# A change to a kernel

A Trainium2 kernel in raw Bass. Each change is traced through the code before it is run; then its result is given, and at the end why.

## The inputs

From the reference program:

~~~python
D_MODEL = 1024
BATCH = 1
SEQ = 256
DEPTH = 2
CHUNK = 64
N_A_LAYERS = DEPTH // 2
N_B_LAYERS = DEPTH - N_A_LAYERS
EPS = 1e-6
MA_HEADS = 8
MA_QK = 64
MA_V = D_MODEL // MA_HEADS
MA_CONV = 4
MA_QK_COLS = 2 * MA_HEADS * MA_QK
MA_PROJ = MA_QK_COLS + 2 * D_MODEL + 2 * MA_HEADS
SB_HEADS = 16
SB_DIM = D_MODEL // SB_HEADS
SB_BLOCK = 128
PEER_HEADS = 8
PEER_NKEYS = 128
PEER_EXPERTS = PEER_NKEYS * PEER_NKEYS
PEER_QDIM = 256
PEER_TOPK = 16
PEER_BLOCK = 128
N_EVEN = (DEPTH + 1) // 2
N_ODD = DEPTH // 2
DIFF_HEADS = 4
DIFF_QK_DIM = 64
DIFF_V_DIM = 2 * DIFF_QK_DIM
ATTN_Q_BLOCK = 128
MOBA_HEADS = 4
MOBA_HEAD_DIM = 128
MOBA_BLOCK = 256
MOBA_TOPK = 3
MOBA_Q_CHUNK = 64
DIFF_QK_W = DIFF_HEADS * 2 * DIFF_QK_DIM
DIFF_V_W = DIFF_HEADS * DIFF_V_DIM
MOBA_W = MOBA_HEADS * MOBA_HEAD_DIM
HY_IN_W = 2 * DIFF_QK_W + DIFF_V_W + 3 * MOBA_W
HY_MIX_W = DIFF_V_W + MOBA_W
GLA_HEADS = 4
GLA_K_W = D_MODEL // 2
GLA_V_W = D_MODEL
GLA_DK = GLA_K_W // GLA_HEADS
LN_EPS = 1e-5
def setup_inputs(seed=0):
    out = dict(first_inputs(seed))
    for name, value in second_inputs(seed + 1).items():
        if name != "x":
            out[name + "_2"] = value
    return out
def setup_inputs(seed=0):
    import zlib
    import numpy as np
    out = dict(_drawn_inputs(seed))
    spreads = {}
    factors = {'ada_b': 3.009,
     'norm_mix_g': 5.918,
     'norm_ffn_g': 4.028,
     'ma_hnorm_g': 7.322,
     'kv_ada_b': 8.0,
     'kv_norm_g': 7.892,
     'k_norm_g': 8.0,
     'sb_q_norm_g': 8.0,
     'diff_lambda_2': 2.998,
     'diff_subln_2': 30.19,
     'gla_b_gate_2': 8.0,
     'gla_norm_2': 26.594}
    for name, (base, spread) in spreads.items():
        noise = np.random.default_rng([zlib.crc32(name.encode()), seed]).standard_normal(out[name].shape)
        drawn = base * np.exp(spread * noise) if base else spread * noise
        out[name] = jnp.asarray(drawn.astype(out[name].dtype))
    for name, factor in factors.items():
        out[name] = (out[name] * factor).astype(out[name].dtype)
    return out
~~~

## The kernel

This version passes the check below. Parts that the changes do not touch are left out, as marked.

~~~python
import numpy as np
import concourse.bass as bass
from concourse import mybir
from concourse.alu_op_type import AluOpType as ALU
from contextlib import ExitStack
D = 1024
T = 256
TB = T // 128
RING = 4
SPLITS = 3
EPS = 1e-6
LN_EPS = 1e-5
# ... lines 13 to 19 left out
FIRST = {}
SPLIT_BEFORE, SPLIT_AT, SPLIT_TILES = {}, {}, []
N_TILES = 0
for _name, _n in TILES:
    FIRST[_name] = N_TILES
    if not _name.startswith("ada"):
        SPLIT_BEFORE[_name] = len(SPLIT_TILES)
        for _t in range(N_TILES, N_TILES + _n):
            SPLIT_AT[_t] = len(SPLIT_TILES)
# ... lines 29 to 32 left out
def build(nc, io, out):
# ... lines 34 to 40 left out
    with ctx:
        def sem(name):
            return ctx.enter_context(nc.semaphore(name))
# ... lines 44 to 57 left out
        mods = nc.dram_tensor("mods", (14, D), fp32, kind="Internal").ap()
# ... lines 59 to 61 left out
        rows = arena[:, 8 * T:8 * T + 3 * D].rearrange("p (r n) -> p r n", r=3)
        tok = arena[:, 8 * T + 3 * D:8 * T + 5 * D].rearrange("p (a n) -> p a n", a=TB)
        COMMON = 8 * T + 5 * D
        SHIFT, SCALE, GAIN = range(3)
        HIGH, REST = 0, 1
# ... lines 67 to 81 left out
        class Chain:
            def __init__(self, eng, name):
                self.eng, self.sem, self.n = eng, sem(name), 0
            def __call__(self, *instructions):
# ... lines 86 to 88 left out
                self.eng.wait_ge(self.sem, self.n)
# ... lines 90 to 99 left out
        mod_stored = sem("mod_stored")
        rows_in = sem("rows_in")
        gate_in = sem("gate_in")
        x_half = sem("x_first_half_ready")
        x_ready = sem("x_ready")
# ... lines 105 to 109 left out
        src_ready = sem("src_ready")
# ... lines 111 to 113 left out
        split_ready = sem("weight_split_ready")
# ... lines 115 to 124 left out
            for n, (s_part, m_part) in enumerate(order):
                mm = pe.matmul(out_, stationary(s_part), moving(m_part), start=start and n == 0, stop=stop and n == 2,
                               skip_group_check=True)
            return mm
        def split_w(t):
            return wsplit[:, SPLIT_AT[t] % SPLITS]
        def high_act(t):
            act.wait_ge(tile_full[t % RING], 16 * (t // RING + 1))
            if SPLIT_AT[t] >= SPLITS:
                act.wait_ge(tiles_used, SPLIT_TILES[SPLIT_AT[t] - SPLITS] + 1)
            act.activation(split_w(t)[:, HIGH, :], ring[:, t % RING, :], ACT.Copy).then_inc(high_ready, 1)
        def highs_act(t0, n):
            for t in range(t0, t0 + n):
                high_act(t)
        def rests_pool(t0, n):
            for t in range(t0, t0 + n):
                pool.wait_ge(high_ready, SPLIT_AT[t] + 1)
                w = split_w(t)
                pool.tensor_tensor(w[:, REST, :], ring[:, t % RING, :], w[:, HIGH, :].bitcast(fp32), ALU.subtract).then_inc(split_ready, 1)
        def lin_rows(t0, bank):
            for c in range(8):
                t = t0 + c
                pe.wait_ge(split_ready, SPLIT_AT[t] + 1)
                w = split_w(t)
                for tb in range(TB):
                    for half in range(2):
                        mm = passes(ps[:, bank + 2 * tb + half, :], lambda part: hTsplit[:, part, c, tb * 128:(tb + 1) * 128],
                                    lambda part: w[:, part, half * 512:(half + 1) * 512], c == 0, c == 7)
                mm.then_inc(tiles_used, 1)
        def lin_cols(t, dst):
            pe.wait_ge(split_ready, SPLIT_AT[t] + 1)
            w = split_w(t)
            for c in range(8):
                mm = passes(dst, lambda part: w[:, part, c * 128:(c + 1) * 128], lambda part: hTsplit[:, part, c, :], c == 0, c == 7)
# ... lines 159 to 161 left out
        def gate_w_act(src):
            act.activation(gate_w(HIGH), src, ACT.Copy).then_inc(gate_w_high, 1)
        def gate_w_dve(n, src):
            dve.wait_ge(gate_w_high, n + 1)
            dve.tensor_tensor(gate_w(REST), src, gate_w(HIGH).bitcast(fp32), ALU.subtract).then_inc(gate_w_ready, 1)
        X_TURNS = {9: 4, 13: 5, 14: 6, 16: 7}
        def src_count(n):
            return 2 * (n - sum(m < n for m in X_TURNS))
        def turn_pe(n, src):
            for g in range(4):
                tb, cg = divmod(g, 2)
                if cg == 0 and n in X_TURNS:
                    pe.wait_ge(x_ready if tb else x_half, X_TURNS[n])
                elif cg == 0:
                    pe.wait_ge(src_ready, src_count(n) + tb + 1)
                if g == 0 and n >= 1:
                    pe.wait_ge(turned_out, 4 * n)
                for q in range(4):
                    c = 4 * cg + q
                    mm = pe.transpose(ps[:, 4 + g, q * 128:(q + 1) * 128], src[:, tb, c * 128:(c + 1) * 128], ident[:])
                mm.then_inc(turned, 1)
        def turn_act(n, dst=hTsplit[:, HIGH]):
            for g in range(4):
                tb, cg = divmod(g, 2)
                act.wait_ge(turned, 4 * n + g + 1)
                act.activation(dst[:, 4 * cg:4 * cg + 4, tb * 128:(tb + 1) * 128],
                               ps[:, 4 + g, :].rearrange("p (q t) -> p q t", q=4), ACT.Copy).then_inc(turned_out, 1)
        def turn_rest_dve(n):
            for g in range(4):
                tb, cg = divmod(g, 2)
                part = lambda k: hTsplit[:, k, 4 * cg:4 * cg + 4, tb * 128:(tb + 1) * 128]
                dve.wait_ge(turned_out, 4 * n + g + 1)
                dve.tensor_tensor(part(REST), ps[:, 4 + g, :].rearrange("p (q t) -> p q t", q=4), part(HIGH).bitcast(fp32),
                                  ALU.subtract).then_inc(x_split_ready, 1)
# ... lines 196 to 203 left out
        def std_act(k, n, src, dst):
            act.wait_ge(var_ready, k + 1)
            act.activation(dst, src, ACT.Sqrt).then_inc(std_ready, 1)
        def rms_act(k, k_sq, junk):
            act.activation(stat[:, 8:9], ident[:, 0:1], ACT.Sqrt)
            for tb in range(TB):
                if k:
                    act.wait_ge(x_ready if tb else x_half, k)
                act.activation(junk[:, tb], x[:, tb], ACT.Square, accum_out=ss[:, tb:tb + 1]).then_inc(squares_ready, 1)
            std_act(k_sq, 2, var, std)
        def rms_dve(k, k_sq, arrived, count, scale, gain):
            dve.wait_ge(squares_ready, 2 * (k + 1))
            dve.tensor_scalar(var, ss, 1.0 / D, EPS, ALU.mult, ALU.add).then_inc(var_ready, 1)
            dve.wait_ge(arrived, count)
            scale_dve(scale, gain)
            dve.wait_ge(std_ready, k_sq + 1)
            after_dve(dve.reciprocal(rstd, std))
        def scale_dve(scale, gain):
            after_dve(dve.scalar_tensor_tensor(out=scale, in0=scale, scalar=1.0, in1=gain, op0=ALU.add, op1=ALU.mult))
        def modulate_dve(dst, shift, scale):
            for tb in range(TB):
                after_dve(dve.scalar_tensor_tensor(out=dst[:, tb], in0=x[:, tb], scalar=rstd[:, tb:tb + 1], in1=scale,
                                                   op0=ALU.mult, op1=ALU.mult))
                dve.tensor_tensor(dst[:, tb], dst[:, tb], shift, ALU.add).then_inc(src_ready, 1)
        def gated_residual_dve(k, gate, tmp, done_tiles):
            dve.wait_ge(tiles_used, done_tiles)
            dve.wait_ge(gate_in, 16 * (k + 1))
            for tb in range(TB):
                y = ps[:, 2 * tb:2 * tb + 2, :].rearrange("p a b -> p (a b)")
                after_dve(dve.tensor_tensor(tmp[:, tb], y, gate, ALU.mult))
                dve.tensor_tensor(x[:, tb], x[:, tb], tmp[:, tb], ALU.add).then_inc(x_ready if tb else x_half, 1)
        def ln_act(k):
            for tb in range(TB):
                act.wait_ge(ln_var, 2 * k + tb + 1)
                act.activation(std[:, tb:tb + 1], var[:, tb:tb + 1], ACT.Sqrt).then_inc(ln_std, 1)
# ... lines 239 to 245 stand in the diff
                after_dve(dve.scalar_tensor_tensor(out=x[:, tb], in0=x[:, tb], scalar=ALPHA, in1=y, op0=ALU.mult, op1=ALU.add))
                after_dve(dve.bn_stats(bn[:, tb, 0, :], x[:, tb, 0:512]), dve.bn_stats(bn[:, tb, 1, :], x[:, tb, 512:1024]))
                after_dve(dve.bn_aggr(agg[:, tb], bn[:, tb].rearrange("p a b -> p (a b)")))
                dve.tensor_scalar(var[:, tb:tb + 1], agg[:, tb, 1:2], LN_EPS, None, ALU.add).then_inc(ln_var, 1)
                after_dve(dve.scalar_tensor_tensor(out=x[:, tb], in0=x[:, tb], scalar=agg[:, tb, 0:1], in1=g, op0=ALU.subtract, op1=ALU.mult))
                dve.wait_ge(ln_std, 2 * k + tb + 1)
                after_dve(dve.reciprocal(rstd[:, tb:tb + 1], std[:, tb:tb + 1]))
                dve.scalar_tensor_tensor(out=x[:, tb], in0=x[:, tb], scalar=rstd[:, tb:tb + 1], in1=b,
                                         op0=ALU.mult, op1=ALU.add).then_inc(x_ready if tb else x_half, 1)
        c_col = stat[:, 64:72]
        silu_c = stat[:, 72:80]
        def ada_tile(t, c, bank, i=0):
# ... lines 258 to 262 left out
        def ada_row_pe(t0, bank, i=0):
            for c in range(8):
                ada_tile(t0 + c, c, bank, i)
        def ada_row_act(row, t0, bank, i=0):
            act.wait_ge(tiles_used, i * 16 + (t0 + 8))
            if row:
                act.wait_ge(mod_stored, i * 32 + 16 * row)
# ... lines 270 to 282 left out
                pe.wait_ge(mod_row_ready, i * 2 + (5 + b))
                ada_row_pe(FIRST["ada_d"] + 8 * b, 2 * (b % 2), i)
            with pe.Fori(0, 2) as i:
                row(0, i)
                row(1, i)
            row(4, 0)
        def ada_d_act():
            with act.Fori(0, 2) as i:
                for b in range(2):
                    ada_row_act(6 + b, FIRST["ada_d"] + 8 * b, 2 * b, i)
            ada_row_act(10, FIRST["ada_d"] + 32, 0)
        def ada_pool(first_row, n_rows):
# ... lines 295 to 312 stand in the diff
            pool.dma_start(dst, mods[row, :].partition_broadcast(128)).then_inc(gate_in, 16)
        PAIRS = 6
        def split_wait(before, p, i):
            pe.wait_ge(split_ready, i * (2 * PAIRS) + (before + p + 1))
        def dense_pe(t0, n, before, jbefore):
            def up(j, p, i, wait):
                split_wait(before, p, i)
                if wait:
                    pe.wait_ge(activated_ready, i * PAIRS + (jbefore + j - 2))
                w = wsplit[:, (before + p) % SPLITS]
                for c in range(8):
                    mm = passes(ps[:, 4 + j % 3, 0:T], lambda part: w[:, part, c * 128:(c + 1) * 128], lambda part: hTsplit[:, part, c, :],
# ... lines 325 to 346 left out
        def dense_act(t0, n, before, jbefore, func):
            def high(p, i):
                t = t0 + p
                act.wait_ge(tile_full[t % RING], i * (16 * 2 * PAIRS // RING) + 16 * (t // RING + 1))
                act.wait_ge(tiles_used, i * (2 * PAIRS) + (t0 + p - SPLITS + 1))
                act.activation(wsplit[:, (before + p) % SPLITS, HIGH, :], ring[:, t % RING, :], ACT.Copy).then_inc(high_ready, 1)
            def activate(j, p, i, wait):
                act.wait_ge(tiles_used, i * (2 * PAIRS) + (t0 + p + 1))
# ... lines 355 to 375 left out
        def dense_dve(t0, n, before, jbefore, factor):
            def rest(p, i):
                t = t0 + p
                dve.wait_ge(high_ready, i * (2 * PAIRS) + (before + p + 1))
                w = wsplit[:, (before + p) % SPLITS]
                dve.tensor_tensor(w[:, REST, :], ring[:, t % RING, :], w[:, HIGH, :].bitcast(fp32), ALU.subtract).then_inc(split_ready, 1)
# ... lines 382 to 385 left out
            def hidden_top(j, p, i, wait):
                dve.wait_ge(product_ready, i * PAIRS + (jbefore + j + 1))
                if wait:
                    dve.wait_ge(tiles_used, i * (2 * PAIRS) + (t0 + p + 1))
# ... lines 390 to 402 left out
            dve.wait_ge(split_ready, before + SPLITS)
# ... lines 404 to 427 left out
        ml_par, ml_gates, ml_fabs, ml_exp, ml_ln, ml_msum, ml_nm_ready = (sem("mlstm_" + s) for s in (
            "params_in", "gates_done", "f_abs_ready", "f_exp_ready", "f_ln_ready", "m_sum_ready", "exp_m_ready"))
# ... lines 430 to 435 left out
        def mlstm_pool():
# ... lines 437 to 439 left out
            for dst, src in ((ml_wg, io["ml_wg"]), (ml_bif, io["ml_bif"]), (ml_conv_w, io["ml_conv_w"]), (ml_mask, io["ml_mask"]),
                             (ml_sel, io["ml_sel"]), (ml_hnorm, io["ml_hnorm"].partition_broadcast(128))):
                pool.dma_start(dst, src).then_inc(ml_par, 16)
        def mlstm_pe():
# ... lines 444 to 462 left out
            for n, src in enumerate((ml_u, ml_nm)):
                for tb in range(TB):
                    at = 8 * (2 * n + tb)
                    mm = pe.transpose(ps[:, 0, at:at + 8], src[:, tb * 128:(tb + 1) * 128], ident[0:8, 0:8])
# ... lines 467 to 497 left out
        def mlstm_act():
# ... lines 499 to 503 left out
            turn_act(0)
            highs_act(ML_T, 3)
# ... lines 506 to 515 left out
            highs_act(ML_T + 11, 8)
# ... lines 517 to 520 left out
            highs_act(ML_T + 19, 5)
# ... lines 522 to 546 left out
            highs_act(FIRST["mlstm_out"], 3)
            std_act(1, 16, ml_stat[:, 1], ml_stat[:, 2])
            turn_act(1)
            highs_act(FIRST["mlstm_out"] + 3, 5)
        def mlstm_dve():
            rms_dve(0, 0, rows_in, 16 * 3, rows[:, SCALE], rows[:, GAIN])
            modulate_dve(tok, rows[:, SHIFT], rows[:, SCALE])
            dve.wait_ge(ml_par, 16 * 6)
            gate_w_dve(0, ml_wg)
            turn_rest_dve(0)
# ... lines 557 to 617 left out
            for tb in range(TB):
                r = ml_stat[:, 3, 8 * tb:8 * tb + 8].unsqueeze(2).broadcast_to([128, 8, 128])
                dve.tensor_tensor(ml_hh[:, tb], ml_hh[:, tb], r, ALU.mult).then_inc(src_ready, 1)
            turn_rest_dve(1)
# ... lines 622 to 639 left out
        (pr_par, pr_q_out, pr_scored, pr_s_out, pr_topped, pr_chosen, pr_exp_in, pr_exp, pr_cols_t, pr_cols_out, pr_onehots,
         pr_built, pr_routed, pr_staged, pr_onehots_j, pr_act_staged, pr_distance, pr_onehots_act) = (sem("peer_" + s) for s in (
             "params_in", "q_out", "scored", "scores_out", "topped", "chosen", "exp_in_ready", "exp_ready", "cols_turned",
             "cols_out", "onehots_ready", "routing_built", "routing_out", "places_staged", "onehots_j_ready", "places_staged_act", "distance_ready", "onehots_act_ready"))
        def peer_pool(l):
            pool.wait_ge(x_ready, 2 * l + 1)
# ... lines 646 to 649 left out
        def onehots_free(eng, l, a, i, first):
            if not first or a >= 4:
                eng.wait_ge(pr_built, i * 8 + (128 * l + a - 3))
# ... lines 653 to 669 left out
        def peer_gate_pool(l):
            pool.wait_ge(pr_built, 128 * (l + 1))
            load_gate(2 * l + 1, edge_b)
        def peer_pe(l, turn, tq, t0):
# ... lines 674 to 700 left out
            for n, src in enumerate((pr_sel[:, 0], pr_sel[:, 1], pr_g.rearrange("p a h k -> p a (h k)"))):
                for tb in range(TB):
                    at = 256 * (n % 2) + 128 * tb
                    mm = pe.transpose(ps[:, 6 + n // 2, at:at + 128], src[:, tb, :], ident[:])
# ... lines 705 to 724 left out
            dense_pe(t0, 128, SPLIT_BEFORE[f"peer{l}"], 128 * l)
        def peer_act(l, turn, k_sq, tq, t0):
            rms_act(2 * l + 1, k_sq, tok)
            highs_act(tq, 2)
            if l == 0:
                ada_row_act(5, FIRST["ada_c"], 4)
            turn_act(turn)
# ... lines 732 to 751 left out
            highs_act(t0, SPLITS)
# ... lines 753 to 774 left out
                act.wait_ge(pr_act_staged, i + (16 * l + 1))
                onehots_act(2, i, first)
                if not first:
                    routing_out(3, i, True)
                routing_out(0, i)
                onehots_act(7, i, first)
                routing_out(1, i)
                routing_out(2, i)
            act.wait_ge(pr_cols_out, 2 * (l + 1))
            turn(0, True)
            with act.Fori(1, 16) as i:
                turn(i, False)
# ... lines 787 to 793 stand in the diff
            def both(f):
                after_dve(*[f(tb) for tb in range(TB)])
            def top16(src, spare, val, idx):
                both(lambda tb: dve.max(val(tb)[:, 0:8], src(tb)))
                both(lambda tb: dve.max_index(idx(tb)[:, 0:8], val(tb)[:, 0:8], src(tb)))
                both(lambda tb: dve.match_replace(spare(tb), val(tb)[:, 0:8], src(tb), -3.0e38))
                both(lambda tb: dve.max(val(tb)[:, 8:16], spare(tb)))
                both(lambda tb: dve.max_index(idx(tb)[:, 8:16], val(tb)[:, 8:16], spare(tb)))
            for s in range(16):
                dve.wait_ge(pr_s_out, 16 * l + s + 1)
                top16(lambda tb: pr_s[:, s % 2, tb], lambda tb: pr_s2[:, tb], lambda tb: pr_val[:, tb, s], lambda tb: pr_idx[:, tb, s])
                dve.memset(stat[:, 253:254], 0.0).then_inc(pr_topped, 1)
# ... lines 806 to 833 left out
            dve.wait_ge(mod_stored, 16 * (14 if l else 11))
# ... lines 835 to 850 left out
                if isinstance(i, int):
                    return routing[:, :, j]
                return routing[:, :, bass.ds(i * PAIRS + j, 1)].rearrange("p t a -> p (t a)")
            dense_dve(t0, 128, SPLIT_BEFORE[f"peer{l}"], 128 * l, weights)
            gated_residual_dve(2 * l + 1, edge_b, tok, t0 + 256)
        sb = Place()
        sb_kvtok = sb(TB, D)
        sb_rows = sb(3, D)
        sb_kg, sb_qg, sb_neg, sb_bias, sb_tri, sb_one = sb(64), sb(64), sb(384), sb(384), sb(128), sb(128)
        sb_k, sb_q, sb_v, sb_sq = sb(TB, D), sb(TB, D), sb(TB, D), sb(TB, D)
        sb_kT, sb_qT = sb(8, T), sb(8, T)
        sb_abs, sb_sp, sb_lm, sb_ca, sb_a = sb(2, 384), sb(2, 384), sb(2, 384), sb(2, 384), sb(2, 384)
# ... lines 863 to 870 stand in the diff
            pool.wait_ge(x_ready, 2)
# ... lines 872 to 881 stand in the diff
            turn_pe(3, sb_kvtok)
            turned_split(3)
            lin_rows(SB_T, 0)
            lin_rows(SB_T + 8, 4)
            pe.wait_ge(sb_ev, 4)
            turn_pe(4, tok)
            ada_row_pe(FIRST["ada_f"], 0)
            pe.wait_ge(mod_row_ready, 13)
            turned_split(4)
            lin_rows(FIRST["sb_q"], 0)
            turn_pe(5, sb_k)
            turn_pe(6, sb_q)
            pe.wait_ge(sb_ev, 6)
            turned_all(6)
            pe.wait_ge(sb_par, 16 * 6)
# ... lines 897 to 899 left out
            def z(h):
                k, q = half(h)
                if h >= 2:
                    pe.wait_ge(sb_lm_r, h - 1)
                pe.matmul(ps[:, h % 2, 0:T], k[:, 0:128], q, start=True, stop=True)
                pe.matmul(ps[:, h % 2, T:384], k[:, 128:T], q[:, 128:T], start=True, stop=True).then_inc(sb_z, 1)
            def cumsum(h):
                k, q = half(h)
                pe.wait_ge(sb_lm_r, h + 1)
                if h >= 2:
                    pe.wait_ge(sb_ca_r, h - 1)
# ... lines 911 to 915 left out
                pe.matmul(o[:, T:384], sb_tri, lm[:, T:384], start=False, stop=True).then_inc(sb_cum, 1)
            def values(h):
                pe.wait_ge(sb_a_r, h + 1)
# ... lines 919 to 922 left out
                pe.matmul(ps[:, 6 + b, at:at + 64], a[:, T:384], v[:, 1], start=False, stop=True).then_inc(sb_pv, 1)
# ... lines 924 to 926 left out
                if g < 7:
                    z(2 * g + 2)
                    z(2 * g + 3)
                cumsum(2 * g)
                cumsum(2 * g + 1)
                for h in (2 * g - 2, 2 * g - 1):
                    if h >= 0:
                        values(h)
            values(14)
            values(15)
            turn_pe(7, sb_out)
            turned_split(7)
# ... lines 939 to 944 stand in the diff
            highs_act(SB_T + 2, 9)
            def out_of_psum(dst, bank, used):
                act.wait_ge(tiles_used, used)
                for tb in range(TB):
                    act.activation(dst[:, tb], ps[:, bank + 2 * tb:bank + 2 * tb + 2, :].rearrange("p a b -> p (a b)"), ACT.Copy).then_inc(sb_ev, 1)
            out_of_psum(sb_k, 0, SB_T + 8)
            highs_act(SB_T + 11, 5)
            out_of_psum(sb_v, 4, SB_T + 16)
            turn_act(4)
            highs_act(FIRST["sb_q"], 2)
            ada_row_act(12, FIRST["ada_f"], 0)
            highs_act(FIRST["sb_q"] + 2, 6)
            out_of_psum(sb_q, 0, FIRST["sb_q"] + 8)
            std_act(4, 64, sb_stat[:, 1], sb_stat[:, 2])
            turn_act(5, sb_kT)
            turn_act(6, sb_qT)
            def softplus(heads):
                for h in heads:
                    act.wait_ge(sb_z, h + 1)
                    if h >= 2:
                        act.wait_ge(sb_lm_r, h - 1)
                    act.activation(sb_abs[:, h % 2], ps[:, h % 2, 0:384], ACT.Abs).then_inc(sb_az, 1)
                for h in heads:
                    act.wait_ge(sb_az, h + 1)
                    act.activation(sb_abs[:, h % 2], sb_abs[:, h % 2], ACT.Exp, scale=-1.0).then_inc(sb_exp, 1)
                for h in heads:
                    act.wait_ge(sb_exp, h + 1)
                    act.activation(sb_abs[:, h % 2], sb_abs[:, h % 2], ACT.Ln, bias=1.0).then_inc(sb_l, 1)
            def part(h):
                act.wait_ge(sb_ca_r, h + 1)
                if h >= 2:
                    act.wait_ge(sb_pv, h - 1)
                act.activation(sb_a[:, h % 2], sb_ca[:, h % 2], ACT.Exp).then_inc(sb_a_r, 1)
            for g in range(8):
                softplus((2 * g, 2 * g + 1))
                for h in (2 * g - 2, 2 * g - 1):
                    if h >= 0:
                        part(h)
            part(14)
            part(15)
            highs_act(FIRST["sb_out"], 3)
            act.wait_ge(sb_pv, 16)
            for tb in range(TB):
                act.activation(sb_out[:, tb], ps[:, 4 + 2 * tb:6 + 2 * tb, :].rearrange("p a b -> p (a b)"), ACT.Copy).then_inc(src_ready, 1)
            turn_act(7)
            highs_act(FIRST["sb_out"] + 3, 5)
# ... lines 991 to 997 stand in the diff
            dve.wait_ge(sb_par, 16 * 6)
            after_dve(dve.tensor_scalar(sb_qg, sb_qg, 0.125, None, ALU.mult))
            for n, (src, seen) in enumerate(((sb_k, 0), (sb_q, 4))):
                for tb in range(TB):
                    dve.wait_ge(sb_ev, seen + tb + 1)
                    after_dve(dve.tensor_tensor(sb_sq[:, tb], src[:, tb], src[:, tb], ALU.mult))
                    after_dve(dve.tensor_reduce(sb_stat[:, 0, 32 * n + 16 * tb:32 * n + 16 * tb + 16],
                                                sb_sq[:, tb].rearrange("p (h v) -> p h v", h=16), AX.X, ALU.add))
                if n == 0:
                    turn_rest_dve(4)
            dve.tensor_scalar(sb_stat[:, 1], sb_stat[:, 0], 1.0 / 64, EPS, ALU.mult, ALU.add).then_inc(var_ready, 1)
            dve.wait_ge(std_ready, 5)
            after_dve(dve.reciprocal(sb_stat[:, 3], sb_stat[:, 2]))
            for n, (src, gain) in enumerate(((sb_k, sb_kg), (sb_q, sb_qg))):
                for tb in range(TB):
                    v = src[:, tb].rearrange("p (h v) -> p h v", h=16)
                    r = sb_stat[:, 3, 32 * n + 16 * tb:32 * n + 16 * tb + 16].unsqueeze(2).broadcast_to([128, 16, 64])
                    after_dve(dve.tensor_tensor(v, v, r, ALU.mult))
                    dve.tensor_tensor(v, v, gain.unsqueeze(1).broadcast_to([128, 16, 64]), ALU.mult).then_inc(src_ready, 1)
            def log1m(h):
                dve.wait_ge(sb_l, h + 1)
                after_dve(dve.scalar_tensor_tensor(out=sb_sp[:, h % 2], in0=ps[:, h % 2, 0:384], scalar=0.0, in1=sb_abs[:, h % 2],
                                                   op0=ALU.max, op1=ALU.add))
                if h >= 2:
                    dve.wait_ge(sb_cum, h - 1)
                dve.tensor_tensor(sb_lm[:, h % 2], sb_sp[:, h % 2], sb_neg, ALU.mult).then_inc(sb_lm_r, 1)
            def log_part(h):
                dve.wait_ge(sb_cum, h + 1)
                if h >= 2:
                    dve.wait_ge(sb_a_r, h - 1)
                dve.scalar_tensor_tensor(out=sb_ca[:, h % 2], in0=ps[:, 2 + h % 2, 0:384], scalar=0.0, in1=sb_bias,
                                         op0=ALU.min, op1=ALU.add).then_inc(sb_ca_r, 1)
# ... lines 1030 to 1034 left out
            turn_rest_dve(7)
            gated_residual_dve(2, sb_gate, tok, FIRST["sb_out"] + 8)
# ... lines 1037 to 1040 left out
        hy_cd, hy_sd, hy_cm, hy_sm = hy(TB, 32), hy(TB, 32), hy(TB, 64), hy(TB, 64)
        hy_mask, hy_subln, hy_lam = hy(384), hy(128), hy(4, 64)
        hy_lp, hy_l2 = hy(2, 64), hy(8)
        hy_s, hy_p, hy_w, hy_wT = hy(4, 384), hy(4, 384), hy(2, 384), hy(2, 384)
        hy_u = hy(2, 384)
        hy_nm, hy_sum, hy_r = hy(4, 4), hy(4, 2), hy(4, 2)
        hy_o, hy_sq = hy(TB, D), hy(TB, 512)
        hy_stat = hy(4, TB * 4)
        (hy_par, hy_ev, hy_lam_in, hy_lam_r, hy_sc, hy_nm_r, hy_p_r, hy_w_r, hy_t_d, hy_t_r, hy_pv, hy_o_r, hy_r_r) = (sem("hy_" + s) for s in (
            "params_in", "proj_out", "lambda_in", "lambda_exp", "scores_done", "neg_max_ready", "p_ready", "w_ready", "w_turned",
            "w_turned_out", "pv_done", "o_ready", "rsum_ready"))
        HY_T = FIRST["hy"]
# ... lines 1053 to 1064 stand in the diff
            lin_rows(HY_T, 0)
            lin_rows(HY_T + 8, 4)
            pe.wait_ge(hy_ev, 2)
            lin_rows(HY_T + 16, 0)
            pe.wait_ge(hy_ev, 6)
            turn_pe(10, hy_ropd)
            turn_pe(11, hy_ropm)
            turned_all(11)
            def scores(u):
                kind, h, n = UNITS[u]
                for m in range(n):
                    i = MAP_AT[u, m]
# ... lines 1077 to 1103 left out
            scores(0)
            scores(1)
            for u in range(8):
                if u < 6:
                    scores(u + 2)
                turn(u)
                if u:
                    values(u - 1)
            values(7)
            turn_pe(12, hy_o)
            turned_split(12)
            lin_rows(HY_T + 24, 0)
# ... lines 1116 to 1121 stand in the diff
                act.wait_ge(tiles_used, HY_T + 8 * n + 8)
                for tb in range(TB):
                    bank = 4 * (n % 2) + 2 * tb
                    act.activation(hy_h[:, tb, D * n:D * n + D], ps[:, bank:bank + 2, :].rearrange("p a b -> p (a b)"), ACT.Copy).then_inc(hy_ev, 1)
            turn_act(10, hy_qkT[:, 0:8])
            turn_act(11, hy_qkT[:, 8:16])
            act.wait_ge(hy_lam_in, 1)
            act.activation(hy_l2[:, 2:4], hy_l2[:, 0:2], ACT.Exp).then_inc(hy_lam_r, 1)
            def soft(u):
                kind, h, n = UNITS[u]
                scale = 64 ** -0.5 if kind == "d" else 128 ** -0.5
                for m in range(n):
# ... lines 1134 to 1167 left out
            highs_act(HY_T + 24, 3)
            turn_act(12)
            highs_act(HY_T + 27, 5)
            highs_act(FIRST["mlp0"], SPLITS)
            ln_act(0)
        def hy_dve():
            turn_rest_dve(9)
            dve.wait_ge(hy_par, 16 * 7)
# ... lines 1176 to 1179 left out
            def rope(src, dst, cos, sin, n, half):
                v = src.rearrange("p (n a f) -> p n a f", n=n, a=2)
                o = dst.rearrange("p (n a f) -> p n a f", n=n, a=2)
# ... lines 1183 to 1190 left out
            for tb in range(TB):
                last = rope(hy_h[:, tb, 0:1024], hy_ropd[:, tb], hy_cd[:, tb], hy_sd[:, tb], 16, 32)
                last.then_inc(src_ready, 1)
                dve.wait_ge(src_ready, src_count(10) + tb + 1)
            dve.wait_ge(hy_ev, 6)
            for tb in range(TB):
                last = rope(hy_h[:, tb, 1536:2560], hy_ropm[:, tb], hy_cm[:, tb], hy_sm[:, tb], 8, 64)
                last.then_inc(src_ready, 1)
                dve.wait_ge(src_ready, src_count(11) + tb + 1)
# ... lines 1200 to 1247 left out
            for tb in range(TB):
                o = hy_o[:, tb, 0:512].rearrange("p (h v) -> p h v", h=4)
                after_dve(dve.tensor_tensor(o, o, hy_stat[:, 3, 4 * tb:4 * tb + 4].unsqueeze(2).broadcast_to([128, 4, 128]), ALU.mult))
                dve.tensor_tensor(o, o, hy_subln.unsqueeze(1).broadcast_to([128, 4, 128]), ALU.mult).then_inc(src_ready, 1)
            turn_rest_dve(12)
            layer_norm_dve(0, HY_T + 32, rows[:, 0], rows[:, 1])
        def ln_pool(k, dst):
            pool.wait_ge(x_ready, 4 + k)
            for r, name in enumerate(("ln_mix_g", "ln_mix_b") if k % 2 == 0 else ("ln_ffn_g", "ln_ffn_b")):
                pool.dma_start(dst[:, r, :], io[name][k // 2, :].partition_broadcast(128)).then_inc(rows_in, 16)
# ... lines 1258 to 1261 left out
        def mlp_act(n, turn):
            turn_act(turn)
            dense_act(FIRST[f"mlp{n}"], 32, SPLIT_BEFORE[f"mlp{n}"], 256 + 32 * n, ACT.Relu)
            ln_act(2 * n + 1)
        def mlp_dve(n, turn):
            turn_rest_dve(turn)
            dense_dve(FIRST[f"mlp{n}"], 32, SPLIT_BEFORE[f"mlp{n}"], 256 + 32 * n, lambda j, i: activated[:, j % 3, :])
            layer_norm_dve(2 * n + 1, FIRST[f"mlp{n}"] + 64, rows[:, 0], rows[:, 1])
# ... lines 1270 to 1279 left out
        gl_ln_rows = gl_qd[:, 0:2]
        gl_pd, gl_po = gl(2, T), gl(2, 128)
        gl_o = gl(TB, D)
        gl_stat = gl(4, TB * 4)
        (gl_par, gl_one_set, gl_low_d, gl_low_r, gl_gd, gl_abs, gl_exp, gl_ln, gl_qk, gl_vr, gl_dec, gl_zeroed, gl_e, gl_qk_r, gl_att, gl_off, gl_p_r,
         gl_pv, gl_o_r) = (sem("gla_" + s) for s in (
             "params_in", "ones_set", "low_done", "low_out", "gate_done", "abs_ready", "exp_ready", "ln_ready", "qk_out", "v_r_out",
             "b_diff_ready", "decayed_zeroed", "decay_ready", "decayed_ready", "att_done", "off_out", "p_ready", "pv_done", "o_out"))
        GL_T = FIRST["gla"]
        def gla_zero_pool():
            pool.memset(gl_qd, 0.0).then_inc(gl_zeroed, 1)
            pool.memset(gl_kd, 0.0).then_inc(gl_zeroed, 1)
# ... lines 1292 to 1300 stand in the diff
            pe.wait_ge(gl_par, 16 * 5)
            pe.wait_ge(gate_w_ready, 2)
            for c in range(8):
                mm = passes(ps[0:16, 6, 0:T], lambda part: gate_w(part)[:, c, :], lambda part: hTsplit[:, part, c, :], c == 0, c == 7)
            mm.then_inc(gl_low_d, 1)
            for c in range(8):
                if c >= 2:
                    pe.wait_ge(gl_qk, c - 1)
                lin_cols(GL_T + c, ps[:, 4 + c % 2, 0:T])
                if c < 4:
                    pe.wait_ge(gl_low_r, 1)
                    if c >= 1:
                        pe.wait_ge(gl_abs, c)
                    pe.matmul(ps[:, 7, 0:T], gl_wu[:, c * 128:(c + 1) * 128], gl_low, start=True, stop=True).then_inc(gl_gd, 1)
            lin_rows(GL_T + 8, 0)
            pe.wait_ge(gl_qk, 8)
            pe.wait_ge(gl_abs, 4)
            lin_rows(GL_T + 16, 4)
            pe.wait_ge(gl_vr, 4)
            def head(lvl, src, h, lo):
                return src[:, lvl, h * T + lo:h * T + lo + 128]
# ... lines 1322 to 1338 left out
                    pe.wait_ge(gl_o_r, 2 * (h - 1))
                v, o = gl_v[:, :, 256 * h:256 * h + 256], ps[:, 6 + h % 2, :]
                pe.matmul(o[:, 0:256], gl_pd[:, h % 2, 0:128], v[:, 0], start=True, stop=True)
                pe.matmul(o[:, 256:512], gl_po[:, h % 2], v[:, 0], start=True, stop=False)
                pe.matmul(o[:, 256:512], gl_pd[:, h % 2, 128:T], v[:, 1], start=False, stop=True).then_inc(gl_pv, 1)
            pe.wait_ge(gl_qk_r, GLA_LEVELS)
            scores(0)
            for h in range(4):
                if h < 3:
                    scores(h + 1)
                values(h)
            turn_pe(15, gl_o)
# ... lines 1351 to 1360 stand in the diff
            for c in range(8):
                act.wait_ge(tiles_used, GL_T + c + 1)
                dst = gl_q[:, c, :] if c < 4 else gl_k[:, c - 4, :]
                act.activation(dst, ps[:, 4 + c % 2, 0:T], ACT.Copy, scale=128 ** -0.5 if c < 4 else 1.0).then_inc(gl_qk, 1)
                high_act(GL_T + c + 3)
                if c < 4:
                    act.wait_ge(gl_abs, c + 1)
                    act.activation(gl_l[:, c % 2], gl_l[:, c % 2], ACT.Exp, scale=-1.0).then_inc(gl_exp, 1)
                    act.wait_ge(gl_exp, c + 1)
                    act.activation(gl_l[:, c % 2], gl_l[:, c % 2], ACT.Ln, bias=1.0).then_inc(gl_ln, 1)
            for lvl in range(GLA_LEVELS):
                act.wait_ge(gl_dec, lvl + 1)
                d = gl_d[:, lvl % 2]
                act.activation(d, d, ACT.Exp).then_inc(gl_e, 1)
                high_act(GL_T + 11 + lvl)
            act.wait_ge(tiles_used, GL_T + 16)
            for tb in range(TB):
                act.activation(gl_v[:, tb], ps[:, 2 * tb:2 * tb + 2, :].rearrange("p a b -> p (a b)"), ACT.Copy).then_inc(gl_vr, 1)
            highs_act(GL_T + 19, 5)
            act.wait_ge(tiles_used, GL_T + 24)
# ... lines 1381 to 1388 left out
                act.wait_ge(gl_pv, h + 1)
                for tb in range(TB):
                    act.activation(gl_o[:, tb, 256 * h:256 * h + 256], ps[:, 6 + h % 2, 256 * tb:256 * tb + 256], ACT.Copy).then_inc(gl_o_r, 1)
            off(0)
            for h in range(4):
                if h < 3:
                    off(h + 1)
                outs(h)
            highs_act(GL_T + 24, 3)
            std_act(7, 8, gl_stat[:, 1], gl_stat[:, 2])
            turn_act(15)
            highs_act(GL_T + 27, 5)
# ... lines 1401 to 1410 stand in the diff
                dve.scalar_tensor_tensor(out=gl_l[:, h % 2], in0=gl_g[:, h % 2], scalar=-1.0, in1=gl_g[:, h % 2], op0=ALU.mult, op1=ALU.max).then_inc(gl_abs, 1)
            def running(h):
                dve.wait_ge(gl_ln, h + 1)
                g = gl_g[:, h % 2]
                after_dve(dve.scalar_tensor_tensor(out=g, in0=g, scalar=0.0, in1=gl_l[:, h % 2], op0=ALU.min, op1=ALU.subtract))
                after_dve(dve.tensor_scalar(g, g, 1.0 / 16, None, ALU.mult))
                after_dve(dve.tensor_tensor_scan(gl_b[:, h, :], gl_one, g, 0.0, ALU.mult, ALU.add))
            for h in range(4):
                logits(h)
                running(h)
            flat_b = gl_b.rearrange("p h t -> p (h t)")
            def halves(lvl, v):
# ... lines 1423 to 1467 left out
            for tb in range(TB):
                o = gl_o[:, tb].rearrange("p (h v) -> p h v", h=4)
                dve.tensor_tensor(o, o, gl_stat[:, 3, 4 * tb:4 * tb + 4].unsqueeze(2).broadcast_to([128, 4, 256]), ALU.mult).then_inc(src_ready, 1)
            turn_rest_dve(15)
            layer_norm_dve(2, GL_T + 32, gl_ln_rows[:, 0], gl_ln_rows[:, 1])
        block = ctx.enter_context(nc.Block())
        @block.sync
        def _(eng):
            eng.dma_start(x[:], io["x"]).then_inc(x_in, 16)
            eng.dma_start(c_col, io["c"]).then_inc(c_in, 16)
            for s in range(RING):
                eng.dma_start(ring[:, s, :], io["stream"][s]).then_inc(tile_full[s], 16)
            for name, n in TILES:
                t0 = FIRST[name]
                free, before = (split_ready, SPLIT_BEFORE[name]) if name in SPLIT_BEFORE else (tiles_used, t0)
                with eng.Fori(0, n // RING - (name == TILES[-1][0])) as i:
                    for s in range(RING):
                        eng.wait_ge(free, i * RING + (before + s + 1))
                        eng.dma_start(ring[:, s, :], io["stream"][bass.ds(i * RING + (t0 + RING + s), 1), :, :].rearrange("a p n -> p (a n)")).then_inc(tile_full[s], 16)
            for tb in range(TB):
                eng.wait_ge(x_ready if tb else x_half, 8)
                eng.dma_start(out.rearrange("b (a p) n -> p (b a) n", p=128)[:, tb], x[:, tb]).then_inc(out_done, 16)
            eng.wait_ge(out_done, 16 * TB)
        @block.gpsimd
        def _(eng):
            eng.dma_start(mods, io["ada_bias"]).then_inc(bias_in, 16)
            eng.dma_start(ident[:], io["ident"]).then_inc(consts_in, 16)
            eng.dma_start(iota[:], io["iota"]).then_inc(consts_in, 16)
            mlstm_pool()
            eng.wait_ge(bias_in, 16)
            ada_pool(0, 2)
            load_rows(0)
            ada_pool(2, 1)
            rests_pool(ML_T, 24)
            ada_pool(3, 2)
            load_gate(0, ml_gate)
            load_rows(1)
            rests_pool(FIRST["mlstm_out"], 8)
            peer_pool(0)
            rests_pool(FIRST["peer0q"], 2)
            ada_pool(5, 1)
            rests_pool(FIRST["peer0q"] + 2, 14)
            ada_pool(6, 5)
            rests_pool(FIRST["peer0"], SPLITS)
# ... lines 1512 to 1523 stand in the diff
            load_rows(3)
            rests_pool(FIRST["sb_out"], 8)
            peer_pool(1)
            rests_pool(FIRST["peer1q"], 16)
            ada_pool(13, 1)
# ... lines 1529 to 1537 stand in the diff
            gla_pool()
            rests_pool(GL_T, 24)
            eng.wait_ge(gl_att, 4)
            ln_pool(2, gl_ln_rows)
            rests_pool(GL_T + 24, 8)
            rests_pool(FIRST["mlp1"], SPLITS)
            ln_pool(3, rows)
            eng.wait_ge(mod_stored, 16 * 14)
        @block.tensor
        def _(eng):
            eng.wait_ge(consts_in, 32)
            eng.wait_ge(silu_c_ready, 1)
# ... lines 1550 to 1552 left out
            eng.wait_ge(mod_row_ready, 3)
# ... lines 1554 to 1562 left out
        def _(eng):
            eng.wait_ge(c_in, 16)
            eng.activation(silu_c, c_col, ACT.Silu).then_inc(silu_c_ready, 1)
            eng.wait_ge(x_in, 16)
            eng.wait_ge(consts_in, 32)
# ... lines 1568 to 1576 left out
        def _(eng):
            eng.wait_ge(consts_in, 32)
            eng.wait_ge(x_in, 16)
# ... lines 1580 to 1675 left out
~~~

## The check

Each version is built for the chip and then run in the instruction-level simulator with its race detector on. The run must end, and the outputs must be finite and agree with the reference within bounds. A version can fail by a data race, a semaphore race, a deadlock, NaN or inf, wrong values, a read of memory that it has not written, or a refusal by the build. The simulator fills memory that was never written with NaN and refuses most reads of bytes that still belong to an earlier tile. The race detector takes semaphore waits and drains, with what follows from them, as order. Queue order serves between TensorE's matmuls and transposes, except in the row-tile case below; on another engine it does not order a compute instruction's write after an earlier compute instruction's read, whatever the distance. It also counts as data races, when nothing orders them, two engines on one PSUM bank and 32-partition quadrant, reads included; two matmuls from different row tiles of one tiling mode into one bank and quadrant; and two Pool instructions in which different Q7 cores both read or both write the same 16 partitions, the cores being counted from each operand's start partition. A wait on an engine's compute instruction covers its earlier compute instructions. Most reads of SBUF or PSUM bytes last written under another tensor's name are refused, padding included.

## Change 1, to the kernel above

~~~diff
--- before.py
+++ after.py
@@ -239,7 +239,7 @@
         def layer_norm_dve(k, done_tiles, g, b):
             bn = stat[:, 16:40].rearrange("p (a b c) -> p a b c", a=2, b=2)
             agg = stat[:, 40:44].rearrange("p (a b) -> p a b", a=2)
-            dve.wait_ge(rows_in, 16 * (12 + 2 * (k + 1)))
+            dve.wait_ge(rows_in, 16 * (9 + 2 * (k + 1)))
             dve.wait_ge(tiles_used, done_tiles)
             for tb in range(TB):
                 y = ps[:, 2 * tb:2 * tb + 2, :].rearrange("p a b -> p (a b)")
@@ -295,18 +295,18 @@
             with pool.Fori(0, n_rows) as i:
                 pool.wait_ge(mod_row_ready, i + (first_row + 1))
                 pool.dma_start(mods[bass.ds(i + first_row, 1), :], mod_row, accum_op=ALU.add).then_inc(mod_stored, 16)
-        def load_rows(k):
+        def load_rows(k, eng=pool, arrived=rows_in):
             layer, second = divmod(k, 2)
             base = SHIFT_ROW[k]
             if k == 2:
-                pool.wait_ge(x_ready, k)
+                eng.wait_ge(x_ready, k)
             elif k:
-                pool.wait_ge(src_ready, src_count(0 if k == 1 else 4) + 2)
+                eng.wait_ge(src_ready, src_count(0 if k == 1 else 4) + 2)
             for r in range(2):
-                pool.wait_ge(mod_stored, 16 * (base + r + 1))
-                pool.dma_start(rows[:, r, :], mods[base + r, :].partition_broadcast(128)).then_inc(rows_in, 16)
+                eng.wait_ge(mod_stored, 16 * (base + r + 1))
+                eng.dma_start(rows[:, r, :], mods[base + r, :].partition_broadcast(128)).then_inc(arrived, 16)
             gain = io["norm_ffn_g" if second else "norm_mix_g"]
-            pool.dma_start(rows[:, GAIN, :], gain[layer, :].partition_broadcast(128)).then_inc(rows_in, 16)
+            eng.dma_start(rows[:, GAIN, :], gain[layer, :].partition_broadcast(128)).then_inc(arrived, 16)
         def load_gate(k, dst):
             row = GATE_ROW[k]
             pool.wait_ge(mod_stored, 16 * (row + 1))
@@ -787,7 +787,7 @@
             routing_out(3, 15)
             dense_act(t0, 128, SPLIT_BEFORE[f"peer{l}"], 128 * l, ACT.Gelu)
         def peer_dve(l, k_sq, t0):
-            rms_dve(2 * l + 1, k_sq, rows_in, 16 * (12 if l else 6), rows[:, SCALE], rows[:, GAIN])
+            rms_dve(2 * l + 1, k_sq, rows_in, 16 * (9 if l else 6), rows[:, SCALE], rows[:, GAIN])
             modulate_dve(tok, rows[:, SHIFT], rows[:, SCALE])
             turn_rest_dve(8 if l else 2)
             dve.wait_ge(pr_par, 32 * (l + 1))
@@ -863,8 +863,8 @@
         sb_stat = sb(4, 64)
         sb_out = sb_sq
         sb_gate = sb(D)
-        (sb_par, sb_rows_in, sb_ev, sb_z, sb_az, sb_exp, sb_l, sb_lm_r, sb_cum, sb_ca_r, sb_a_r, sb_pv, sb_o_r) = (sem("sb_" + s) for s in (
-            "params_in", "kv_rows_in", "kvq_out", "z_done", "abs_ready", "exp_ready", "ln_ready", "log1m_ready", "cumsum_done",
+        (sb_par, sb_rows_in, sb_h_rows_in, sb_ev, sb_z, sb_az, sb_exp, sb_l, sb_lm_r, sb_cum, sb_ca_r, sb_a_r, sb_pv, sb_o_r) = (sem("sb_" + s) for s in (
+            "params_in", "kv_rows_in", "h_rows_in", "kvq_out", "z_done", "abs_ready", "exp_ready", "ln_ready", "log1m_ready", "cumsum_done",
             "log_a_ready", "a_ready", "pv_done", "o_out"))
         SB_T = FIRST["sb"]
         def sb_rows_pool():
@@ -872,10 +872,10 @@
             for r in range(2):
                 pool.dma_start(sb_rows[:, r, :], mods[KV_ROW + r, :].partition_broadcast(128)).then_inc(sb_rows_in, 16)
             pool.dma_start(sb_rows[:, 2, :], io["kv_norm_g"].partition_broadcast(128)).then_inc(sb_rows_in, 16)
-        def sb_pool():
+        def sb_params_act():
             for dst, src in ((sb_kg, io["k_norm_g"].partition_broadcast(128)), (sb_qg, io["sb_q_norm_g"].partition_broadcast(128)),
                              (sb_neg, io["sb_neg"]), (sb_bias, io["sb_bias"]), (sb_tri, io["sb_tri"]), (sb_one, io["ones"])):
-                pool.dma_start(dst, src).then_inc(sb_par, 16)
+                act.dma_start(dst, src).then_inc(sb_par, 16)
         def sb_pe():
             ada_row_pe(FIRST["ada_e"], 4)
             pe.wait_ge(mod_row_ready, 12)
@@ -939,6 +939,8 @@
             lin_rows(FIRST["sb_out"], 0)
         def sb_act():
             rms_act(2, 3, tok)
+            load_rows(2, act, sb_h_rows_in)
+            sb_params_act()
             highs_act(SB_T, 2)
             ada_row_act(11, FIRST["ada_e"], 4)
             turn_act(3)
@@ -991,7 +993,7 @@
         def sb_dve():
             rms_dve(2, 3, sb_rows_in, 16 * 3, sb_rows[:, 1], sb_rows[:, 2])
             modulate_dve(sb_kvtok, sb_rows[:, 0], sb_rows[:, 1])
-            dve.wait_ge(rows_in, 16 * 9)
+            dve.wait_ge(sb_h_rows_in, 16 * 3)
             scale_dve(rows[:, SCALE], rows[:, GAIN])
             modulate_dve(tok, rows[:, SHIFT], rows[:, SCALE])
             turn_rest_dve(3)
@@ -1053,12 +1055,12 @@
         UNITS = [("d", h, 2) for h in range(4)] + [("m", h, 1) for h in range(4)]
         MAPS = [(u, m) for u, (_, _, n) in enumerate(UNITS) for m in range(n)]
         MAP_AT = {um: i for i, um in enumerate(MAPS)}
-        def hy_pool():
-            pool.wait_ge(x_ready, 4)
+        def hy_params_act():
+            act.wait_ge(x_ready, 4)
             for dst, src in ((hy_cd, io["cos_d"]), (hy_sd, io["sin_d"]), (hy_cm, io["cos_m"]), (hy_sm, io["sin_m"]), (hy_mask, io["hy_mask"]),
                              (hy_subln, io["diff_subln"].partition_broadcast(128)),
                              (hy_lam.rearrange("p a b -> p (a b)"), io["diff_lambda"].partition_broadcast(128))):
-                pool.dma_start(dst, src).then_inc(hy_par, 16)
+                act.dma_start(dst, src).then_inc(hy_par, 16)
         def hy_pe():
             turn_pe(9, x)
             turned_split(9)
@@ -1116,6 +1118,7 @@
         def hy_act():
             highs_act(HY_T, 2)
             turn_act(9)
+            hy_params_act()
             highs_act(HY_T + 2, 1)
             for n in range(3):
                 highs_act(HY_T + 8 * n + 3, 8 if n < 2 else 5)
@@ -1292,9 +1295,11 @@
         def gla_pool():
             pool.wait_ge(x_ready, 6)
             pool.memset(gl_one, 1.0).then_inc(gl_one_set, 1)
+        def gla_params_act():
+            act.wait_ge(x_ready, 6)
             for dst, src in ((gl_wl, io["gla_low"]), (gl_wu, io["gla_up"]), (gl_bg, io["gla_bg"]), (gl_mask, io["gla_mask"]),
                              (gl_norm, io["gla_norm"].partition_broadcast(128))):
-                pool.dma_start(dst, src).then_inc(gl_par, 16)
+                act.dma_start(dst, src).then_inc(gl_par, 16)
         def gla_pe():
             turn_pe(14, x)
             turned_split(14)
@@ -1351,10 +1356,11 @@
             turned_split(15)
             lin_rows(GL_T + 24, 0)
         def gla_act():
+            highs_act(GL_T, 2)
+            gla_params_act()
+            turn_act(14)
             act.wait_ge(gl_par, 16 * 5)
             gate_w_act(gl_wl)
-            highs_act(GL_T, 2)
-            turn_act(14)
             high_act(GL_T + 2)
             act.wait_ge(gl_low_d, 1)
             act.activation(gl_low, ps[0:16, 6, 0:T], ACT.Copy).then_inc(gl_low_r, 1)
@@ -1401,10 +1407,10 @@
             highs_act(FIRST["mlp1"], SPLITS)
             ln_act(2)
         def gla_dve():
+            turn_rest_dve(14)
             dve.wait_ge(gl_par, 16 * 5)
             dve.wait_ge(gl_one_set, 1)
             gate_w_dve(1, gl_wl)
-            turn_rest_dve(14)
             def logits(h):
                 dve.wait_ge(gl_gd, h + 1)
                 after_dve(dve.tensor_scalar(gl_g[:, h % 2], ps[:, 7, 0:T], gl_bg[:, h:h + 1], None, ALU.add))
@@ -1512,12 +1518,10 @@
             onehots_pool(0)
             peer_gate_pool(0)
             sb_rows_pool()
-            load_rows(2)
-            sb_pool()
-            load_gate(2, sb_gate)
             rests_pool(SB_T, 2)
             ada_pool(11, 1)
             rests_pool(SB_T + 2, 14)
+            load_gate(2, sb_gate)
             rests_pool(FIRST["sb_q"], 2)
             ada_pool(12, 1)
             rests_pool(FIRST["sb_q"] + 2, 6)
@@ -1529,9 +1533,9 @@
             rests_pool(FIRST["peer1"], SPLITS)
             onehots_pool(1)
             peer_gate_pool(1)
+            rests_pool(HY_T, 8)
             ln_pool(0, rows)
-            hy_pool()
-            rests_pool(HY_T, 32)
+            rests_pool(HY_T + 8, 24)
             rests_pool(FIRST["mlp0"], SPLITS)
             ln_pool(1, rows)
             gla_zero_pool()
~~~

### Trace

1. Hunks in order.
- `layer_norm_dve`: the `rows_in` base goes from 12 to 9.
- `load_rows`: gains `eng` and `arrived`, with Pool and `rows_in` as defaults.
- `peer_dve`: `rows_in` count for l=1 goes from 12 to 9.
- New semaphore `sb_h_rows_in`.
- `sb_pool` becomes `sb_params_act`: six DMAs on `sb_par`.
- `sb_act`: adds `load_rows(2, act, sb_h_rows_in)` and the parameters after `rms_act`.
- `sb_dve`: waits `sb_h_rows_in` for 48.
- `hy_pool` becomes `hy_params_act`: seven DMAs, called after `turn_act(9)`.
- `gla_pool` keeps the `gl_one` memset; `gla_params_act` has five DMAs.
- `gla_act`: highs, parameters and turn 14 come before the `gl_par` wait and `gate_w_act`.
- `gla_dve`: `turn_rest_dve(14)` comes first.
- Pool program: `load_rows(2)` and `sb_pool` go; `load_gate(2, sb_gate)` moves behind `rests_pool(SB_T + 2, 14)`.
- Pool program: `ln_pool(0, rows)` moves behind eight HY rests.

2. Does every `rows_in` count still match? `load_rows(0)` gives 3, `load_rows(1)` gives 6, and `load_rows(3)` gives 9. `ln_pool(k)` adds two each: 11, 13, 15, 17. The waits are `16 * (9 if l else 6)` and `16 * (9 + 2 * (k + 1))`, which gives 11, 13, 15, 17. Each wait is for the full total then issued. The groups cannot mix: `load_rows(3)` waits for `src_ready` at src_count(4)+2 = 10, after DVE passed the 6 in peer0. `ln_pool(0)` waits `x_ready` 4, which follows DVE's wait for 9. The counts agree.

3. The new semaphore: three DMAs of 16 and one wait for 48. The Trainium skill, on DMA semaphores, says only the full sum proves landing; 48 is the full sum. The names list and the tuple both grow by one at the same position, third. The default arguments are evaluated at the `def`, where `rows_in` already exists.

4. Can `load_rows(2)` on ACT overwrite `rows` too early? It does `eng.wait_ge(x_ready, k)` with k=2. `x_ready` reaches 2 at the second half of `gated_residual_dve(1)`, after DVE's peer0 modulate read `rows`. `rms_act(2, 3, tok)` before it writes `tok`, at columns 8T+3D up, disjoint from `rows`. The next DMA into `rows`, `load_rows(3)` on Pool, waits for `src_ready` 10. That is the second increment of `modulate_dve(tok, ...)`, which itself follows the `sb_h_rows_in` wait. WAR and WAW are both ordered.

5. Are the `mods` rows ready, and can ACT block on its own later work? The wait is `mod_stored` 16*(base+r+1). The values of SHIFT_ROW are left out. In the old Pool program this wait stood before `ada_pool(11, 1)`, so it asks at most 176. Pool's `ada_pool(6, 5)` reaches 176 in peer0, and DVE waits `16 * 11` there before the residual. ACT's wait is therefore already met, and `ada_row_act(11, ...)` behind it is not needed. No cycle.

6. The six `sb_par` DMAs write arena space that peer0 used. Who might still use it? ACT has waited `x_ready` 2. That increment follows DVE's wait for `tiles_used` of the last peer0 tile. PE reached that tile after consuming the one-hots (Pool, ACT, DVE), and after `activated_ready`. The Pool one-hot work is consumed by PE before the dense part. ACT's `rms_act` in front of the DMAs touches x, `tok`, `ident` and `stat` columns, while `Place()` allocates other space as far as the printed lines show. The readers, DVE (`dve.wait_ge(sb_par, 16 * 6)`) and PE (`pe.wait_ge(sb_par, 16 * 6)`), wait for all 96. Closed.

7. Are these DMAs legal on the ACT queue? The Trainium skill's DMA page restricts cast and accumulate to GpSimd. `load_rows` has no `accum_op`; the accumulating DMA in `ada_pool` stays on Pool. A cast would need different dtypes on the two sides or a float32r destination: `rows` lies in the same arena as `tok`. A `.bitcast(fp32)` operand is subtracted from `gl_wl`, which points to fp32. The `io` dtypes and `Place` itself are left out, so this rests on those uses.

8. `load_gate(2, sb_gate)`, moved. Its row is at most 10, by the reasoning of step 5, so the `mod_stored` wait is met. It may read a `mods` row while row 11's accumulate is in flight, but those are different DRAM bytes. `sb_gate` was freed by `x_ready` 2, waited on by Pool in `sb_rows_pool`. `gate_in`: the DMA of gate 1 was complete before DVE's residual 1, hence before `x_ready` 2; gate 2 brings 48. DVE's `gated_residual_dve(2)` waits 48. Does Pool reach it? `rests_pool(SB_T + 2, 14)` needs `high_ready` from ACT and slots freed by PE. PE needs `sb_ev` and turns, none of which needs `gate_in`. Gate 3 waits `pr_built` 256, far behind. Closed.

9. HY on ACT: `highs_act(HY_T, 2)`, `turn_act(9)`, then `act.wait_ge(x_ready, 4)`. `turn_pe(9, x)` itself waited `x_ready` 4 for tb=1, so this is met at once. The target space was freed by residual 3; `turn_act(9)` writes hTsplit, not hy space. DVE does `turn_rest_dve(9)` and then waits 16*7 = 112, the sum of seven. `hy_h` is written by ACT into other names.

10. Pool: `rests_pool(HY_T, 8)` before `ln_pool(0, rows)`. Tiles HY_T+2 to +7 need ACT highs, which follow DMAs that do not block. PE `lin_rows(HY_T, 0)` frees slots. `ln_pool` then waits `x_ready` 4, already reached. `layer_norm_dve(0)` reads `rows` much later, behind `rows_in` 176. No new loop.

11. GLA order. `highs_act(GL_T, 2)` needs tiles from mlp0 used and stream tiles loaded, with no need of `gl_par`. The wait `x_ready` 6: four residuals plus LN 0 and LN 1 give 6. That completes on DVE after `ln_act(1)`, which ACT already issued. The DMAs then overwrite space of `rows` whose last readers are in LN 1, which the wait for `x_ready` 6 covers. PE `turn_pe(14, x)` waits `x_ready` 6, ACT turns, DVE splits, then both go to `gl_par` 80 (5*16). ACT `gate_w_act` raises `gate_w_high` to 2, DVE waits n+1 = 2 and raises `gate_w_ready` to 2, and PE waits 2 after `turned_split(14)`. The order is the same on all three engines, so no cycle.

12. Could `gate_w` share bytes with the splits now written before it? Its definition is left out. `high_act(GL_T + 2)` fills the third slot before `gl_low_d` in both orders, so all three slots are live while PE reads `gate_w`. An alias would already break the passing version. PE also reads hTsplit and `gate_w` in one matmul, so they are distinct.

13. Did any wait on `gl_par` also carry Pool's `gl_one` or zeroing? `gl_one` is read only by DVE's scan, behind `dve.wait_ge(gl_one_set, 1)`. The zeroing has `gl_zeroed`; its waiter lies in left-out lines, but the semaphore exists for that purpose. `gl_ln_rows` is written only after `gl_att` 4, and DVE waits `rows_in` 15*16 for it.

14. Weighing: no fault was found. The riskiest new access is ACT's DMA into `rows` and the sb parameters while Pool no longer orders them. It is closed by `eng.wait_ge(x_ready, k)` in front and by `dve.wait_ge(sb_h_rows_in, 16 * 3)` behind. The remaining risk lies in left-out lines: dtypes, `Place` overlap and the `gl_zeroed` waiter. The forecast is that the version passes.

Verdict before the run: it passes the check (chance of passing: 87 in 100).

### Result

The version failed with a semaphore race.

~~~text
SemaphoreRace: Pool (I-1490) increments semaphore 127:weight_split_ready from 608 to 609 and is not ordered after SP (I-14739)'s wait for it >= 607, which can be met by DVE (I-13521) (incremented it to 607) and also by this update: on hardware the wait may pass after either.
~~~

## Trying a fix

The message names Pool's increment of `split_ready` from 608 to 609, SP's wait for 607 and DVE's increment to 607. `SPLIT_BEFORE["hy"]` recounts as 24+8+16+256+16+8+8+16+256 = 608, so 609 is the rest of tile HY_T. Its chain, `high_ready` from ACT, asks for peer1's split tile 605 used and HY_T loaded. That orders Pool behind DVE's 606 and SP's wait for 605, neither behind DVE's 607 nor behind SP's wait for 607. Formerly `ln_pool(0, rows)` stood first and its `x_ready` 4 followed every DVE split. Moving `rests_pool(HY_T, 8)` ahead removed that order. Pool must see all 608 increments before adding one. A wait on `split_ready` itself supplies this and keeps the move. The other returns to Pool keep theirs: `sb_rows_pool` likely waits `x_ready` 2, `gla_pool` waits 6.

~~~diff
--- before.py
+++ after.py
@@ -1534,4 +1534,5 @@
             onehots_pool(1)
             peer_gate_pool(1)
+            eng.wait_ge(split_ready, SPLIT_BEFORE["hy"])
             rests_pool(HY_T, 8)
             ln_pool(0, rows)
~~~

Pool's 609 now follows all DVE increments up to 608, so SP's waits for 605 to 608 and PE's for the same tiles are safe: the uncounted increment comes after the counted ones. Every increment beyond 608 until mlp0 is Pool's own. DVE reaches 608 without later Pool work, so no deadlock should arise. The count is recounted from printed calls and the name table. The remaining risk is a second fault in HY or GLA, hidden until now by this stop. Chance of passing: 85 in 100.

The patched version passed the check.

The run confirms that the order before the first HY rest closes the reported race; the patched version was not run on a chip. The patch cures the fault and keeps the move: it gives up only the overlap of that rest with DVE's last peer1 rests. "and the name table" is false: `TILES` is left out, so the count rests on printed calls. "Pool must see all 608 increments before adding one" is too strict: for each wait, an order behind the wait itself would serve as well.

## Why change 1 failed

The rule behind the message is this: an increment that a wait did not count must be ordered after that wait, or after the increments that the wait counted. `split_ready` is raised by DVE in `dense_dve` and by Pool in `rests_pool`, so each handover needs such an order. Before the change, DVE's residual and the `x_ready` wait behind it gave it at the handover to HY.

The code gives the damage. If the order is lost on a chip, SP can reload a `ring` slot that DVE's subtract still reads. No chip run shows how often.

The trace in hindsight. Step 10 went wrong. It visited the moved `rests_pool(HY_T, 8)`, noted that "`ln_pool` then waits `x_ready` 4, already reached", and closed with "No new loop". It tested only for deadlock and for the arrival of the rows. It never asked what the `x_ready` wait had ordered for the instructions once behind it.

The printed `.then_inc(split_ready, 1)` in both `rest` of `dense_dve` and `rests_pool`, with SP's `eng.wait_ge(free, i * RING + (before + s + 1))`, shows a shared counter. The wait in `high_act` on `SPLIT_TILES[SPLIT_AT[t] - SPLITS] + 1` looks three split tiles back, so it cannot stand for DVE's last rests.

Step 14 therefore named the wrong riskiest place: the DMAs moved to ACT are not in the message. The counts of steps 2, 3 and 11 hold. In the patched version Pool waits on the shared counter itself before its first HY rest.

To carry over. When a wait moves behind instructions that raise a counter which another engine raised before, check each wait that the other engine's increments are meant to meet: the new first increment must be ordered after that wait or after the increments that it counts. Waits on that counter may otherwise be met by the wrong increment.
